# A change to a kernel

A Trainium2 kernel in raw Bass for eight cores. Each change is traced through the code before it is run; then its result is given, and at the end why.

## The inputs

From the reference program:

~~~python
D_MODEL = 2048
BATCH = 4
SEQ = 2048
DEPTH = 1
DEC_BATCH = 128
DEC_SEQ = 4
PAST_LEN = 16384
PAGE_SIZE = 128
POOL_WINDOWS = (2, 4, 8, 16)
N_POOL_GROUPS = len(POOL_WINDOWS)
D_POOL = D_MODEL // 2
POOL_GROUP = D_POOL // N_POOL_GROUPS
POOL_BUF = max(POOL_WINDOWS) - 1
N_HEADS = 4
HEAD_QK = D_MODEL // (2 * N_HEADS)
HEAD_V = D_MODEL // N_HEADS
MLSTM_CHUNK = 64
D_FF = ((8 * D_MODEL // 3 + 255) // 256) * 256
PLE_DIM = 256
EPS = 1e-6
kernel_name = 'hybrid_pool_mlstm_decoder_step'
def setup_inputs(seed: int = 0) -> dict:
    key = jax.random.key(seed)
    ks = jax.random.split(key, 32)
    def nrm(k, shape, scale=1.0):
        return jax.random.normal(k, shape, jnp.float32) * scale
    H, K, V = N_HEADS, HEAD_QK, HEAD_V
    n_in = D_POOL + 2 * H * K + 2 * H * V + 2 * H + 2 * D_MODEL
    return {
        'x_prompt': nrm(ks[0], (BATCH, SEQ, D_MODEL)),
        'x_sample': nrm(ks[1], (DEC_BATCH, DEC_SEQ, D_MODEL)),
        'p_prompt': nrm(ks[2], (DEPTH, BATCH, SEQ, PLE_DIM)),
        'p_sample': nrm(ks[3], (DEPTH, DEC_BATCH, DEC_SEQ, PLE_DIM)),
        'state_pool': nrm(ks[4], (DEPTH, DEC_BATCH, POOL_BUF, D_POOL)),
        'state_C': nrm(ks[5], (DEPTH, DEC_BATCH, H, K, V), 0.5),
        'state_n': nrm(ks[6], (DEPTH, DEC_BATCH, H, K), 0.5),
        'state_m': nrm(ks[7], (DEPTH, DEC_BATCH, H)),
        'g_pre_mix': 1.0 + nrm(ks[8], (DEPTH, D_MODEL), 0.05),
        'w_in': nrm(ks[9], (DEPTH, D_MODEL, n_in), D_MODEL ** -0.5),
        'b_i': nrm(ks[10], (DEPTH, H), 0.1),
        'b_f': jnp.linspace(3.0, 6.0, H, dtype=jnp.float32)[None, :] + nrm(ks[11], (DEPTH, H), 0.1),
        'w_pool_grp': nrm(ks[12], (DEPTH, N_POOL_GROUPS, POOL_GROUP, POOL_GROUP), POOL_GROUP ** -0.5),
        's_pool': 1.0 + nrm(ks[13], (DEPTH, D_POOL), 0.1),
        'g_head': 1.0 + nrm(ks[14], (DEPTH, H, V), 0.05),
        'w_pa': nrm(ks[15], (DEPTH, D_POOL, D_MODEL), D_POOL ** -0.5),
        'w_pb': nrm(ks[16], (DEPTH, H * V, D_MODEL), (H * V) ** -0.5),
        'w_out': nrm(ks[17], (DEPTH, D_MODEL, D_MODEL), D_MODEL ** -0.5),
        'g_post_mix': 1.0 + nrm(ks[18], (DEPTH, D_MODEL), 0.05),
        'g_pre_ffn': 1.0 + nrm(ks[19], (DEPTH, D_MODEL), 0.05),
        'w_gate': nrm(ks[20], (DEPTH, D_MODEL, D_FF), D_MODEL ** -0.5),
        'w_up': nrm(ks[21], (DEPTH, D_MODEL, D_FF), D_MODEL ** -0.5),
        'w_down': nrm(ks[22], (DEPTH, D_FF, D_MODEL), D_FF ** -0.5),
        'g_post_ffn': 1.0 + nrm(ks[23], (DEPTH, D_MODEL), 0.05),
        'w_ple': nrm(ks[24], (DEPTH, PLE_DIM, D_MODEL), PLE_DIM ** -0.5),
        'w_ple_gate': nrm(ks[25], (DEPTH, D_MODEL, D_MODEL), D_MODEL ** -0.5),
    }
~~~

## The kernel

This version passes the check below. Parts that the changes do not touch are left out, as marked.

~~~python
import concourse.bass as bass
import concourse.mybir as mybir
import contextlib
import numpy as np
from concourse.bass_utils import run_bass_kernel_spmd
F32 = mybir.dt.float32
BF16 = mybir.dt.bfloat16
ALU = mybir.AluOpType
AF = mybir.ActivationFunctionType
AX = mybir.AxisListType
DM = 2048
NPFX = 1024
# ... lines 13 to 34 left out
    def up(self, name, *event, by=1):
        self.n[name] = self.n.get(name, 0) + by
        self.value_of[(name, *event)] = self.n[name]
        return self.sem(name), by
    def landed(self, name, *event):
        return self.up(name, *event, by=16)
    def at(self, name, *event):
        return self.sem(name), self.value_of.get((name, *event), 1)
# ... lines 43 to 71 left out
class Pace:
    def __init__(self, gen, rate):
        self.gen, self.rate, self.acc = gen, rate, 0.0
    def tick(self):
        self.acc += self.rate
        while self.acc >= 1.0:
            self.acc -= 1.0
            next(self.gen, None)
    def rest(self):
        for _ in self.gen:
            pass
def flat(t):
    return t.rearrange("p a b -> p (a b)")
# ... lines 85 to 142 left out
        L.ps = ps
        L.x = din("x", [NPFX + T, DM])
        L.xT_in = din("xT", [48, 128, 368])
        L.pT_in = din("pT", [3, 128, 736])
        L.posh = din("posh", [1, HALO])
        L.spoolT = din("spoolT", [4, 128, 2 * NSEQ * 20])
        L.sC = din("sC", [NSEQ, 4, 256, 512])
        L.snT = din("snT", [4, 128, 32])
        L.smT = din("smT", [1, 64])
        L.smP = din("smP", [4, NSEQ])
        L.cst = din("cst", [128, NCONST])
        L.ghT_in = din("ghT", [128, 16])
        L.g_head = din("g_head", [1, 2048])
        L.wig_t = din("wig_t", [128, 128])
        L.wk_t = din("wk_t", [4, 128, 4096])
        L.wq_t = din("wq_t", [8, 128, 2048])
        L.wv_t = din("wv_t", [16, 128, 2048])
        L.wo_t = din("wo_t", [4, 128, 8192])
        L.wu_t = din("wu_t", [8, 128, 2048])
        L.wpool_t = din("wpool_t", [128, 2048])
        L.wmg_t = din("wmg_t", [16, 128, 7168])
        L.wout_t = din("wout_t", [16, 128, 2048])
        L.wgu_t = din("wgu_t", [44, 128, 4096])
        L.wdn_t = din("wdn_t", [16, 128, 5632])
        L.wpg_t = din("wpg_t", [16, 128, 2304])
        L.y_out = dout("y", [48, 128, 368])
        L.poolP = dout("poolP", [128, 120])
        L.CP = dout("CP", [4, 256, 512])
        L.nP = dout("nP", [128, 8])
        L.mP = dout("mP", [1, 4])
        L.poolS = dout("poolS", [4, 128, 480])
        L.CS = dout("CS", [NSEQ, 4, 256, 512])
        L.nS = dout("nS", [4, 128, 32])
        L.mS = dout("mS", [4, NSEQ])
        L.x1s = nc.dram_tensor("x1s", [3, 128, 16 * 368], F32).ap()
        L.fsc = nc.dram_tensor("fsc", [128, DN_KEPT * 368], F32).ap()
        A = L.A = Arena(big, SBUF_BYTES)
        B = Bump(A, 0, SBUF_BYTES)
        L.csb = B.alloc([128, NCONST], F32)
# ... lines 182 to 185 left out
        L.identF, L.tri, L.triS, L.onesS = take(128), take(128), take(64, 64), take(64, 64)
        L.selE, L.selT = take(17, 64), take(64, 16)
        L.gT, L.spT, L.bibc, L.bfbc = take(16), take(8), take(4), take(4)
        L.g1T, L.g2T, L.g3T = take(16), take(16), take(16)
        L.sel = L.selE[:, 0:16]
        L.identB = B.alloc([128, 128], BF16)
        L.onesF = B.alloc([128, 128], F32)
        L.onesB = B.alloc([128, 128], BF16)
        L.ghT = B.alloc([128, 16], F32)
        L.kts = B.alloc([64, 4, 256], BF16)
        L.vts2 = B.alloc([128, 4, 512], BF16)
        L.vts = L.vts2[0:64]
        L.mhalf = B.alloc([128, 1], F32)
        L.gst = B.alloc([128, 17, 16], F32)
        L.dmbS = B.alloc([64, 4], F32)
        L.bLS = B.alloc([64, 4], F32)
        L.mxrow = B.alloc([1, 64], F32)
        L.bLrow = B.alloc([1, 64], F32)
        L.mrun = B.alloc([1, 4], F32)
        L.emf = B.alloc([128, 4], F32)
        L.scr = B.alloc([128, 96], F32)
        L.ssz = B.alloc([128, 64], F32)
        L.wg = B.alloc([128, 16, 8], BF16)
        L.nZ = B.alloc([128, 4, 2], F32)
        L.emR = B.alloc([128, 64], F32)
        L.decR = B.alloc([128, 64], F32)
        L.dec_t = B.alloc([4, 64], F32)
        L.wkS = B.alloc([64, 4], F32)
        L.mnew_sm = B.alloc([16, 4], F32)
        L.mprevT = B.alloc([4, 16], F32)
        L.BD = B.alloc([4, 4, 16], F32)
        L.icnt = B.alloc([128, 4, HALO], F32)
        L.hT = B.alloc([128, 16, HALO + T], BF16)
        o_R1 = L.o_R1 = B.p
        L.bmT = B.alloc([128, 16, T], BF16)
        L.HnM = A.view(o_R1 + 1536, [128, 16, 8, 128], BF16)
        o_R3 = B.p
        L.kT = B.alloc([128, 8, T], BF16)
        L.aT = L.kT
        o_R2 = B.p
        L.wo_ = [B.alloc([128, 16, 512], BF16) for _ in range(2)]
        L.wkq = [A.view(o_R2 + i * 8192, [128, 16, 256], BF16) for i in range(4)]
        o_R4 = B.p
        L.qT = B.alloc([128, 2, 2, T], BF16)
        L.vtok = B.alloc([128, 9, 1024], BF16)
# ... lines 231 to 235 left out
        L.xbuf = [xst[XBUF[i]] for i in range(17)]
        PB = Bump(A, o_R5, o_END)
        L.hTP = PB.alloc([128, 16, NPFX], BF16)
        L.kP = PB.alloc([128, 8, 1024], BF16)
        L.xbf = [A.view(o_R3 + i * 4096, [128, DM], BF16) for i in range(2)]
        L.xjk = A.view(o_R3 + 8192, [128, DM], BF16)
        L.gbuf = A.view(o_R4 + 24576, [128, 9, 32], F32)
        L.pgst = A.view(o_R4 + 24576 + 1152, [128, 8, 4], F32)
        L.psT = [ps[:, i * 1024:(i + 1) * 1024].bitcast(BF16).rearrange("p (a b) -> p a b", a=16) for i in range(2)]
        LB = Bump(A, o_R5, o_END)
        L.Zst = LB.alloc([128, 2, 1024], F32)
        L.Zbf = LB.alloc([128, 2, 1024], BF16)
        L.nbf = LB.alloc([128, 2, 2], BF16)
        o_samp = LB.p
        L.Cb = [LB.alloc([128, 2, 2, 512], BF16) for _ in range(3)]
        L.qe = [LB.alloc([128, 2, 64], BF16) for _ in range(2)]
        L.qn = [LB.alloc([128, 2, 64], F32) for _ in range(2)]
        L.sgo_s = [LB.alloc([128, 4, 64], F32) for _ in range(2)]
        L.Sp_s = [LB.alloc([64, 64], BF16) for _ in range(2)]
        L.ebR = [LB.alloc([128, 64], F32) for _ in range(2)]
        L.ebD = LB.alloc([64, 64], F32)
        L.wkm = LB.alloc([64, 16], F32)
        L.wkmb = [LB.alloc([64, 16], BF16) for _ in range(2)]
        L.nsT = [LB.alloc([128, 2, 16], F32) for _ in range(2)]
        L.hN = LB.alloc([128, 4, 64], F32)
        L.hQ = LB.alloc([128, 4, 64], F32)
        L.dnR = LB.alloc([128, 64], F32)
        L.rsR = LB.alloc([128, 64], F32)
        o_samp_end = LB.p
        L.so = [LB.alloc([128, 512], F32) for _ in range(2)]
        L.bmb = [LB.alloc([128, 512], BF16) for _ in range(3)]
        L.Sp = [LB.alloc([128, 128], BF16) for _ in range(3)]
# ... lines 268 to 355 left out
    def bank(L, i, n=512):
        return L.ps[:, i * 512: i * 512 + n]
# ... lines 358 to 363 left out
def pe_program(pe, L, S):
# ... lines 365 to 431 left out
    def sample_scalars():
# ... lines 433 to 446 left out
        pe.matmul(tps[:, 432:496], L.onesF[0:4, :], flat(L.BD), start=True, stop=True).then_inc(*up("gate_pe", 16, "dec"))
# ... lines 448 to 482 left out
    ins.then_inc(*up("front_pe", "nZ"))
# ... lines 484 to 490 left out
    for j in range(24):
# ... lines 492 to 495 left out
        if j == 3:
            pe.wait_ge(*at("front_dve", "nZ"))
# ... lines 498 to 507 left out
    def sample_prep(h):
# ... lines 509 to 515 left out
        elif h == 2:
            pe.wait_ge(*at("sample_dve", 1, "rs"))
        else:
            pe.wait_ge(*at("sample_dve", h - 1, "Sp"))
            pe.wait_ge(*at("sample_dve", h - 1, "ebR"))
# ... lines 521 to 529 left out
        pe.wait_ge(*at("sample_dve", h, "ebD"))
# ... lines 531 to 536 left out
    def sample_units(v):
        h, s2 = v // 8, v % 8
        pe.wait_ge(*at("Cb%d" % (v % 3), v))
        if v % 8 == 0:
            pe.wait_ge(*at("sample_dve", h, "qn"))
            if h % 2 == 0:
                pe.wait_ge(*at("sample_dve", h + 1, "qn"))
                pe.wait_ge(*at("sample_act", h + 1, "kts"))
            else:
                pe.wait_ge(*at("sample_dve", h - 1, "rs"))
# ... lines 547 to 553 left out
    def sample_fin(h):
# ... lines 555 to 568 left out
        pe.wait_ge(*at("sample_dve", h, "n new"))
# ... lines 570 to 641 left out
    def to_features(pair, i):
        bps = bank(3)[:, 256:512].bitcast(BF16).rearrange("p (a b) -> p a b", b=128)
        pe.wait_ge(*at("step_dve", pair, "bm", i))
        pe.wait_ge(*at("step_dve", pair, "nZ", min(i + 1, 15)))
        if i >= 1:
            pe.wait_ge(*at("step_act", pair, "bmT", i - 1))
        for e4 in range(4):
            ins = pe.transpose(bps[:, e4, :], L.bmb[i % 3][:, e4 * 128:(e4 + 1) * 128], L.identB)
        ins.then_inc(*up("step_pe", pair, "bmT", i))
    def prompt(pair, side):
# ... lines 652 to 654 left out
        def scores(i):
            tt, hp = STEPS[i]
            h, t0 = pair * 2 + hp, tt * 128
            if i >= 1:
                pe.wait_ge(*at("step_dve", pair, "kw", i - 1))
# ... lines 660 to 677 left out
        def chunk(i):
# ... lines 679 to 682 left out
            pe.wait_ge(*at("step_dve", pair, "nbf", i - 2 if i >= 2 else -1))
            pe.wait_ge(*at("step_dve", pair, "Sp", i))
            pe.wait_ge(*at("step_dve", pair, "kw", i))
            if i >= 1:
                pe.wait_ge(*at("step_dve", pair, "nZ", i - 1))
            if i >= 2:
                pe.wait_ge(*at("step_act", pair, "bmT", i - 2))
            for dc in range(2):
                pe.matmul(D, L.qT[:, hp, dc, t0:t0 + 128], L.nbf[:, hp, dc:dc + 1], start=dc == 0, stop=False)
            pe.matmul(D, L.Sp[i % 3], L.onesB[:, 0:1], start=False, stop=True)
            for dc in range(2):
                ins = pe.matmul(un[:, dc:dc + 1], L.kw[i % 3][:, dc * 128:(dc + 1) * 128], L.onesB[:, 0:1], start=True, stop=True)
            ins.then_inc(*up("step_pe", pair, "den", i))
            pe.wait_ge(*at("step_act", pair, "Zbf", i - 2 if i >= 2 else -1))
            if i >= 1:
                pe.wait_ge(*at("step_dve", pair, "bm", i - 1))
            for dc in range(2):
                pe.matmul(N, L.qT[:, hp, dc, t0:t0 + 128], L.Zbf[:, hp, dc * 512:(dc + 1) * 512], start=dc == 0, stop=False)
            pe.matmul(N, L.Sp[i % 3], v, start=False, stop=True).then_inc(*up("step_pe", pair, "num", i))
            if i >= 1:
                pe.wait_ge(*at("step_dve", pair, "Z", i - 1))
            for dc in range(2):
                ins = pe.matmul(bank(5 + dc), L.kw[i % 3][:, dc * 128:(dc + 1) * 128], v, start=True, stop=True)
# ... lines 706 to 709 left out
        for i in range(16):
# ... lines 711 to 719 left out
            side.tick()
# ... lines 721 to 735 left out
    nu = 0
    def free_u(nu):
        if nu < 2:
            pe.wait_ge(*at("step_act", 1, "so", 14 + nu))
        elif nu == 2:
            pe.wait_ge(*at("step_dve", 1, "bm", 15))
        elif nu == 3:
            pe.wait_ge(*at("step_act", 1, "bmT", 15))
        elif nu >= 4:
            pe.wait_ge(*at("pool_act", "bank", nu - 4))
    def mix(g, banks, nu):
        for c in (2 * g, 2 * g + 1):
            for t0, n in CH:
                if g:
                    free_u(nu)
                elif nu >= 4:
                    pe.wait_ge(*at("pool_act", "mix 0", nu - 4))
                b_ = bank(banks[nu % 4], n)
# ... lines 754 to 758 left out
                ins.then_inc(*up("pool_pe", "bank" if g else "mix 0", nu))
                nu += 1
        return nu
    side.rate = 0.6
    for k, c in enumerate(U_ORDER):
        pe.wait_ge(*at(U_IN[k % 5], "u", k))
        for t0 in (0, 368, 736):
            free_u(nu)
            for kc in range(16):
                ins = pe.matmul(bank(ub[nu % 4], 368), L.wur[k % 5][:, kc, :], L.hT[:, kc, t0:t0 + 368],
                                start=kc == 0, stop=kc == 15)
            ins.then_inc(*up("pool_pe", "bank", nu))
            if nu == 1:
                to_features(1, 15)
            nu += 1
            side.tick()
        if c % 2 == 1 and k >= 3:
            if k == 3:
                pe.wait_ge(*at("wpl"))
            nu = mix(c // 2 + 1, ub, nu)
    side.rest()
    it = 0
    for c in range(16):
        w = L.wmg[c % 2]
# ... lines 783 to 797 stand in the diff
                ins = pe.matmul(pgb, w[:, 16 + kc, :], L.hT[:, kc, HALO + t0:HALO + t0 + n], start=kc == 0, stop=kc == 15)
            ins.then_inc(*up("merge_pe", "gb", it))
            if it == 0:
                mix(0, (4, 5, 6, 7), 0)
            if it >= 2:
                pe.wait_ge(*at("merge_dve", "ya", it - 2))
            for kc in range(16):
                ins = pe.matmul(pyb, w[:, 40 + kc, :], L.bmT[:, kc, t0:t0 + n], start=kc == 0, stop=kc == 15)
            ins.then_inc(*up("merge_pe", "yb", it))
            if it == 0:
                pe.wait_ge(*at("pool_act", "mix 0", 5))
            for kc in range(8):
                ins = pe.matmul(pya, w[:, 32 + kc, :], L.aT[:, kc, t0:t0 + n], start=kc == 0, stop=kc == 7)
            ins.then_inc(*up("merge_pe", "ya", it))
# ... lines 812 to 818 left out
    def norm2(c, pb):
        column_sums(c, "acc2", L.acc2[:, 0, 0:CH[c][1]], pb)
    for c in range(3):
        t0, n = CH[c]
        for q in range(8):
            m = c * 8 + q
            bb = (0, 2, 6)[m % 3]
            if q == 1 and c > 1:
                norm2(c - 2, 5)
            if q == 0:
                pe.wait_ge(*at("merge_dve", "mg", 45 + c))
            if m == 0:
                pe.wait_ge(*at("merge_act", "b", 46))
            if m in (1, 2):
                pe.wait_ge(*at("merge_dve", "ya", 45 + m))
            if m >= 3:
                pe.wait_ge(*at("out_act", "y", m - 3))
            pe.wait_ge(*at("wout%d" % q))
            for j in range(2):
                for kc in range(16):
                    ins = pe.matmul(bank(bb + j, n), L.wot[2 * q + j][:, kc, :], L.mgT[:, kc, t0:t0 + n], start=kc == 0, stop=kc == 15)
            ins.then_inc(*up("out_pe", "y", m))
            if c > 0 and q == 0:
                norm1(c - 1, 4)
    def state_updates():
        yield
        for u in range(64):
            pe.wait_ge(*at("state_dve", "kw", u))
            if u >= 1:
                pe.wait_ge(*at("state_dve", "C", u - 1))
            for dc in range(2):
                ins = pe.matmul(bank(6 + dc), L.kwm[u % 3][:, dc * 128:(dc + 1) * 128], L.vts2[:, u // 16, :], start=True, stop=True)
# ... lines 851 to 853 left out
    for it, (fc, c) in enumerate(GU_SEQ):
        w = L.wgu[gu_slot(fc)]
        t0, n = CH[c]
        bb = (it % 3) * 2
# ... lines 858 to 866 left out
        for half in range(2):
            for kc in range(16):
                if it == GU_FIRST[c] and half == 0 and kc % 2 == 0:
                    pe.wait_ge(*at("out_act", "h2T", c, kc // 2))
                ins = pe.matmul(bank(bb + half, n), w[:, 16 * half + kc, :], L.h2T[c][:, kc, :], start=kc == 0, stop=kc == 15)
# ... lines 872 to 879 left out
        if it >= 12:
            if it == 12:
                pe.wait_ge(*at("out_dve", "rs2", 2))
            side.tick()
    side.rest()
    def norm3(c):
        n = CH[c][1]
        pe.wait_ge(*at("down_dve", "acc", DN_LAST[c]))
        if c == 0:
            pe.wait_ge(*at("state_dve", "C", 63))
# ... lines 890 to 905 left out
    for it, (b, c) in enumerate(PL_SEQ):
        t0, n = CH[c]
        bb = (it % 3) * 2
        pg, pp = bank(bb, n), bank(bb + 1, n)
# ... lines 910 to 927 left out
def act_program(act, L, S):
# ... lines 929 to 1031 left out
    def sample_prep(h):
# ... lines 1033 to 1035 left out
        if h >= 2:
            act.wait_ge(*at("sample_dve", h - 2, "bmT"))
        act.activation(L.sgo_s[hp], ops, AF.Sigmoid).then_inc(*up("sample_act", h, "sgo"))
# ... lines 1039 to 1043 left out
    def sample_fin(h):
        act.wait_ge(*at("sample_dve", h, "hN"))
        act.activation(L.hQ, L.hN, AF.Square).then_inc(*up("sample_act", h, "hQ"))
        yield
        act.wait_ge(*at("sample_dve", h, "rs"))
# ... lines 1049 to 1059 left out
    def projections(pair, banks, side):
        nb = len(banks)
        j = 0
        for i in range(12):
            if i < 4:
                for t0, n in CH:
                    if j % 2 == 0:
                        act.wait_ge(*at("proj_pe", pair, j))
                        if pair == 1 and j == 0:
                            act.wait_ge(*at("step_pe", 0, "kv", 15))
                            act.wait_ge(*at("sample_dve", 1, "qn"))
                        act.copy(L.qT[:, i // 2, i % 2, t0:t0 + n], bank(banks[j % nb], n)).then_inc(*up("proj_act", pair, j))
                    j += 1
                    if side:
                        side.tick()
            else:
                hp, c = (i - 4) // 4, (i - 4) % 4
                cs = slice(hp * 512 + c * 128, hp * 512 + (c + 1) * 128)
                for t3 in range(3):
# ... lines 1079 to 1087 left out
                    if side:
                        side.tick()
                j += 1
                if side:
                    side.tick()
    def prompt(pair, side):
        bps = bank(3)[:, 256:512].bitcast(BF16).rearrange("p (a b) -> p a b", b=128)
        act.wait_ge(*at("proj_dve", pair, 43))
        act.copy(flat(L.Zbf), flat(L.Zst)).then_inc(*up("step_act", pair, "Zbf", -1))
        def sigmoid_o(i):
            act.wait_ge(*at("step_pe", pair, "o", i))
            if i >= 2:
                act.wait_ge(*at("step_dve", pair, "bm", i - 2))
            act.activation(L.so[i % 2], bank(i % 2), AF.Sigmoid).then_inc(*up("step_act", pair, "so", i))
        def norm_and_state(i):
# ... lines 1103 to 1105 left out
            act.wait_ge(*at("step_dve", pair, "d4", i))
            if i >= 3:
                act.wait_ge(*at("step_pe", pair, "bmT", i - 3))
# ... lines 1109 to 1111 left out
            if tt < 7:
                act.wait_ge(*at("step_dve", pair, "Z", i))
                act.copy(L.Zbf[:, hp, :], L.Zst[:, hp, :]).then_inc(*up("step_act", pair, "Zbf", i))
        def to_features(i):
            tt, hp = STEPS[i]
            h = pair * 2 + hp
            act.wait_ge(*at("step_pe", pair, "bmT", i))
            if pair == 0 and i == 0:
                act.wait_ge(*at("pair_dve", "H moved"))
            act.copy(L.bmT[:, h * 4:(h + 1) * 4, tt * 128:(tt + 1) * 128], bps).then_inc(*up("step_act", pair, "bmT", i))
        sigmoid_o(0)
        for i in range(16):
# ... lines 1124 to 1126 left out
            side.tick()
# ... lines 1128 to 1139 left out
    nu = 0
    def mix(g, banks, nu):
        for c in (2 * g, 2 * g + 1):
            for t0, n in CH:
                act.wait_ge(*at("pool_pe", "bank" if g else "mix 0", nu))
                act.mul(L.aT[:, c, t0:t0 + n], bank(banks[nu % 4], n), L.spT[:, c:c + 1]).then_inc(
                    *up("pool_act", "bank" if g else "mix 0", nu))
                nu += 1
        return nu
    side.rate = 0.6
    for k, c in enumerate(U_ORDER):
        for t0 in (0, 368, 736):
            act.wait_ge(*at("pool_pe", "bank", nu))
# ... lines 1153 to 1155 left out
            act.copy(L.uT[(c // 2) % 2][:, c % 2, t0:t0 + 368], bank(ub[nu % 4], 368)).then_inc(*up("pool_act", "bank", nu))
            nu += 1
            side.tick()
        if c % 2 == 1 and k >= 3:
            nu = mix(c // 2 + 1, ub, nu)
    side.rest()
    it = 0
    for c in range(16):
        for t0, n in ((0, 512), (512, 512), (1024, 64)):
            bb = (it % 2) * 4
            if it == 0:
                mix(0, (4, 5, 6, 7), 0)
            act.wait_ge(*at("merge_pe", "ga", it))
            if it == 0:
# ... lines 1170 to 1176 stand in the diff
    def rsqrt(dst, which, c):
        act.wait_ge(*at("out_dve", which, c))
        act.activation(dst, dst, AF.Ln).then_inc(*up("out_act", which, c, "ln"))
        act.wait_ge(*at("out_act", which, c, "ln"))
        act.activation(dst, dst, AF.Exp, scale=-0.5).then_inc(*up("out_act", which, c))
    def residual(c, q):
        t0, n = CH[c]
        place = X1_AT[c * 8 + q]
        xv = L.x1b[place][:, :, 0:n]
        act.wait_ge(*at("out_dve", "x1", c, q))
        if q == 0:
            if c > 0:
                act.wait_ge(*at("out_pe", "acc2", c - 1))
            act.activation(L.acc2[:, :, 0:n], xv, AF.Square).then_inc(*up("out_act", "sq2", c, q))
        else:
            if q >= 3:
                act.wait_ge(*at("out_dve", "acc2", c, q - 2))
            act.activation(L.sqb[q % 2][:, :, 0:n], xv, AF.Square).then_inc(*up("out_act", "sq2", c, q))
        act.dma_start(out=L.x1s[c][:, 2 * q * n:(2 * q + 2) * n].rearrange("p (a n) -> p a n", a=2), in_=xv).then_inc(
            *landed(X1_OUT[c * 8 + q], c, q))
        if (c, q) == (2, 0):
            act.wait_ge(*at("x1s late", 1, 7))
        for j in range(2):
            k = 2 * q + j
            ins = act.mul(L.h2T[c][:, k, :], xv[:, j, :], L.g2T[:, k:k + 1])
        ins.then_inc(*up("out_act", "h2T", c, q))
    for c in range(3):
        n = CH[c][1]
        for q in range(8):
            m = c * 8 + q
            bb = (0, 2, 6)[m % 3]
            pv = L.ps[:, bb * 512:(bb + 2) * 512].rearrange("p (a b) -> p a b", a=2)[:, :, 0:n]
            if c > 0:
                if q == 0:
                    rsqrt(L.rs1[:, 0:CH[c - 1][1]], "rs1", c - 1)
                else:
                    if q == 1 and c > 1:
                        rsqrt(L.rs2[c - 2][:, 0:CH[c - 2][1]], "rs2", c - 2)
                    residual(c - 1, q - 1)
                    if q == 7:
                        residual(c - 1, 7)
# ... lines 1218 to 1229 left out
    for it, (fc, c) in enumerate(GU_SEQ):
        n = CH[c][1]
        if it == 1:
            rsqrt(L.rs1[:, 0:CH[2][1]], "rs1", 2)
            rsqrt(L.rs2[1][:, 0:CH[1][1]], "rs2", 1)
        if it == 11:
            rsqrt(L.rs2[2][:, 0:CH[2][1]], "rs2", 2)
# ... lines 1237 to 1246 stand in the diff
        act.activation(dst, dst, AF.Ln).then_inc(*up("down_act", "ln", c))
        act.wait_ge(*at("down_act", "ln", c))
        act.activation(dst, dst, AF.Exp, scale=-0.5).then_inc(*up("down_act", "rs3", c))
    def features(c, b):
# ... lines 1251 to 1282 left out
    for it, (b, c) in enumerate(PL_SEQ):
# ... lines 1284 to 1291 left out
        act.activation(L.sg[it % 4][:, 0:n], bank((it % 3) * 2, n), AF.Sigmoid).then_inc(*up("ple_act", it))
# ... lines 1293 to 1295 left out
def dve_program(dve, L, S):
# ... lines 1297 to 1302 left out
    dve.memset(flat(L.gst), 0.0).then_inc(*up("front_dve", "zeros"))
    dve.memset(flat(L.vts2[64:128]), 0.0).then_inc(*up("front_dve", "vts zero"))
# ... lines 1305 to 1457 left out
    dve.wait_ge(*at("front_pe", "nZ"))
    dve.tensor_copy(flat(L.nZ), bank(3, 8)).then_inc(*up("front_dve", "nZ"))
# ... lines 1460 to 1477 left out
    def sample_prep(h):
# ... lines 1479 to 1485 left out
        dve.tensor_tensor(q4(L.qe[hp]), q4(L.qT[:, hp, :, NM:T]), em4, ALU.mult).then_inc(*up("sample_dve", h, "qe"))
        dve.wait_ge(*at("gate_act", 16, "wkS"))
        dve.tensor_scalar(L.wkm, L.sel, L.wkS[:, h:h + 1], None, ALU.mult).then_inc(*up("sample_dve", h, "wkf"))
        dve.wait_ge(*at("sample_dve", h, "wkf"))
        dve.tensor_copy(L.wkmb[hp], L.wkm).then_inc(*up("sample_dve", h, "wkm"))
# ... lines 1491 to 1496 left out
        dve.tensor_copy(L.ebR[hp], mb7[:, 192:256]).then_inc(*up("sample_dve", h, "ebR"))
        dve.tensor_copy(L.vts[:, h, :], L.vtok[0:64, 8, hp * 512:(hp + 1) * 512]).then_inc(*up("sample_dve", h, "vts"))
        dve.wait_ge(*at("sample_dve", h, "qe"))
# ... lines 1500 to 1503 left out
    def sample_fin(h):
# ... lines 1505 to 1509 left out
        dve.tensor_tensor(L.dnR, D, L.ebR[hp], ALU.max).then_inc(*up("sample_dve", h, "d0"))
        dve.wait_ge(*at("sample_dve", h, "d0"))
        dve.scalar_tensor_tensor(L.dnR, D, -1.0, L.dnR, ALU.mult, ALU.max).then_inc(*up("sample_dve", h, "d1"))
        dve.wait_ge(*at("sample_dve", h, "d1"))
        dve.reciprocal(L.dnR, L.dnR).then_inc(*up("sample_dve", h, "d2"))
        dve.wait_ge(*at("sample_dve", h, "d2"))
        dve.tensor_tensor(L.hN, NT, L.dnR.unsqueeze(1).broadcast_to([128, 4, 64]), ALU.mult).then_inc(*up("sample_dve", h, "hN"))
        dve.tensor_tensor(nv, nv, L.decR[:, h * 16:(h + 1) * 16].unsqueeze(1).broadcast_to([128, 2, 16]), ALU.mult).then_inc(
            *up("sample_dve", h, "n dec"))
        dve.wait_ge(*at("sample_dve", h, "n dec"))
        dve.tensor_tensor(flat(nv), flat(nv), npn, ALU.add).then_inc(*up("sample_dve", h, "n new"))
        yield
        dve.wait_ge(*at("sample_pe", h, "sq"))
        dve.tensor_scalar(L.rsR, mb7[:, 352:416], 1.0 / 512, EPS, ALU.mult, ALU.add).then_inc(*up("sample_dve", h, "rs"))
        dve.wait_ge(*at("sample_act", h, "hQ"))
        dve.wait_ge(*at("sample_pool", h, "sgo"))
        dve.tensor_tensor(L.hN, L.hN, L.sgo_s[hp], ALU.mult).then_inc(*up("sample_dve", h, "h o"))
        dve.wait_ge(*at("sample_dve", h, "h o"))
        dve.wait_ge(*at("sample_act", h, "rs"))
        dve.tensor_tensor(L.bmT[:, h * 4:(h + 1) * 4, NM:T], L.hN, L.rsR.unsqueeze(1).broadcast_to([128, 4, 64]), ALU.mult).then_inc(
# ... lines 1530 to 1538 left out
    def projections(pair, banks, side):
        nb = len(banks)
        j = 0
        for i in range(12):
            if i < 4:
                for t0, n in CH:
# ... lines 1545 to 1548 left out
                    if side:
                        side.tick()
            else:
                hp, c = (i - 4) // 4, (i - 4) % 4
                cs = slice(hp * 512 + c * 128, hp * 512 + (c + 1) * 128)
                for t3 in range(3):
# ... lines 1555 to 1563 left out
                    if side:
                        side.tick()
                dve.wait_ge(*at("proj_pe", pair, j))
                if pair == 1 and i == 4:
                    for k in range(2):
                        dve.wait_ge(*at("CP%d" % k, 0))
                dve.tensor_copy(L.Zst[:, hp, :].rearrange("p (d e) -> p d e", d=2)[:, :, c * 128:(c + 1) * 128],
                                bank(banks[j % nb], 256).rearrange("p (d e) -> p d e", d=2)).then_inc(*up("proj_dve", pair, j))
                j += 1
                if side:
                    side.tick()
    def prompt(pair, side):
# ... lines 1576 to 1579 left out
        dve.tensor_copy(L.nbf, L.nZ[:, pair * 2:pair * 2 + 2, :]).then_inc(*up("step_dve", pair, "nbf", -1))
        def scores(i):
# ... lines 1582 to 1586 left out
            dve.scalar_tensor_tensor(L.Sp[i % 3], mA[:, 0:128], L.gst[:, slot, h:h + 1], L.tri, ALU.mult, ALU.mult).then_inc(
                *up("step_dve", pair, "Sp", i))
            dve.tensor_scalar(L.kw[i % 3], ktr[:, 0:256], L.gst[:, slot, 4 + h:5 + h], None, ALU.mult).then_inc(
                *up("step_dve", pair, "kw", i))
        def chunk(i):
# ... lines 1592 to 1596 left out
            dve.tensor_scalar(d3, D, L.gst[:, slot, 8 + h:9 + h], None, ALU.max).then_inc(*up("step_dve", pair, "d3", i))
            dve.wait_ge(*at("step_dve", pair, "d3", i))
            dve.scalar_tensor_tensor(d3, D, -1.0, d3, ALU.mult, ALU.max).then_inc(*up("step_dve", pair, "d3b", i))
            dve.wait_ge(*at("step_dve", pair, "d3b", i))
            dve.reciprocal(d4, d3).then_inc(*up("step_dve", pair, "d4", i))
            dve.scalar_tensor_tensor(L.nZ[:, h, :], L.nZ[:, h, :], dec, un, ALU.mult, ALU.add).then_inc(
                *up("step_dve", pair, "nZ", i))
            dve.wait_ge(*at("step_pe", pair, "kv", i))
            dve.wait_ge(*at("step_act", pair, "Zbf", i - 2 if i >= 2 else -1))
            Z = L.Zst[:, hp, :]
            dve.scalar_tensor_tensor(Z, Z, dec, L.ps[:, 5 * 512:7 * 512], ALU.mult, ALU.add).then_inc(
                *up("step_dve", pair, "Z", i))
            if tt < 7:
                dve.wait_ge(*at("step_dve", pair, "nZ", i))
                dve.tensor_copy(L.nbf[:, hp, :], L.nZ[:, h, :]).then_inc(*up("step_dve", pair, "nbf", i))
            else:
                dve.wait_ge(*at("step_dve", pair, "Z", i))
                dve.wait_ge(*at("gate_act", "emf"))
                dve.tensor_scalar(Z, Z, L.emf[:, h:h + 1], None, ALU.mult).then_inc(*up("step_dve", pair, "C out", hp))
                dve.tensor_scalar(L.nZ[:, h, :], L.nZ[:, h, :], L.emf[:, h:h + 1], None, ALU.mult).then_inc(
                    *up("step_dve", pair, "n out", hp))
        scores(0)
        scores(1)
        for i in range(16):
# ... lines 1621 to 1625 left out
            dve.scalar_tensor_tensor(L.bmb[i % 3], N, col(i, 4), L.so[i % 2], ALU.mult, ALU.mult).then_inc(
                *up("step_dve", pair, "bm", i))
            side.tick()
# ... lines 1629 to 1642 left out
    side.rest()
    side = Pace(samples(1), 0.75)
    prompt(1, side)
    dve.wait_ge(*at("pool_dve", "cnt", 0))
    def window_means(k, c):
# ... lines 1648 to 1653 stand in the diff
        dve.tensor_copy(e[:, j, :, 15:19], u[:, HALO + NM:HALO + T].rearrange("p (s j) -> p s j", j=4)).then_inc(
            *up("pool_dve", "ext", c))
        cur, step, bi = u[:, 0:HALO + NM], 1, 0
        while step < w:
            nxt = L.sab[bi]
            if step > 1:
                dve.wait_ge(*at("pool_dve", "sum", c, step // 2))
# ... lines 1661 to 1666 stand in the diff
        dve.wait_ge(*at("pool_dve", "head", c))
        if k >= 4:
            dve.wait_ge(*at("pool_pe", "bank", MIX_LAST[g + 2]))
        dve.tensor_tensor(z[:, 0:HALO], hd[:, 0:HALO], u[:, HALO:2 * HALO], ALU.subtract)
        dve.scalar_tensor_tensor(z[:, HALO:NM], cur[:, 2 * HALO:], 1.0 / w, u[:, 2 * HALO:HALO + NM], ALU.mult, ALU.subtract).then_inc(
# ... lines 1672 to 1677 left out
            dve.tensor_tensor(nxt[:, :, step:19], cur[:, :, step:19], cur[:, :, 0:19 - step], ALU.add).then_inc(
                *up("pool_dve", "esum", c, step))
            cur, step, bi = nxt, step * 2, bi ^ 1
        dve.wait_ge(*at("pool_dve", "esum", c, w // 2))
        dve.scalar_tensor_tensor(z[:, NM:T].rearrange("p (s j) -> p s j", j=4), cur[:, :, 15:19], 1.0 / w, e[:, j, :, 15:19],
# ... lines 1683 to 1690 stand in the diff
    for c in range(16):
        for t0, n in ((0, 512), (512, 512), (1024, 64)):
            bb = (it % 2) * 4
            sa, sb = L.sga[(it + 1) % 2][:, 0:n], L.sgb[(it + 1) % 2][:, 0:n]
            dve.wait_ge(*at("merge_pe", "yb", it))
# ... lines 1696 to 1702 stand in the diff
            dve.wait_ge(*at("merge_dve", "ya", it))
            dve.tensor_tensor(L.mgT[:, c, t0:t0 + n], sa, sb, ALU.add).then_inc(*up("merge_dve", "mg", it))
            it += 1
    def add1(c, q):
# ... lines 1707 to 1712 left out
    def add2(c, q):
        n = CH[c][1]
        a2 = L.acc2[:, :, 0:n]
        dve.wait_ge(*at("out_act", "sq2", c, q))
        if q >= 2:
            dve.wait_ge(*at("out_dve", "acc2", c, q - 1))
        dve.tensor_tensor(a2, a2, L.sqb[q % 2][:, :, 0:n], ALU.add).then_inc(*up("out_dve", "acc2", c, q))
    def fold(which, acc, c):
        n = CH[c][1]
        dve.wait_ge(*at("out_dve", which, c, 7))
        dve.tensor_tensor(acc[:, 0, 0:n], acc[:, 0, 0:n], acc[:, 1, 0:n], ALU.add).then_inc(*up("out_dve", which, c))
# ... lines 1724 to 1727 left out
    def residual(c, q):
        n = CH[c][1]
        m = c * 8 + q
        y, xv = L.yp[m % NYP][:, :, 0:n], L.x1b[X1_AT[m]][:, :, 0:n]
        dve.wait_ge(*at("out_act", "y", m))
        if q == 0:
            dve.wait_ge(*at("out_act", "rs1", c))
        for j in range(2):
            k = 2 * q + j
            ins = dve.scalar_tensor_tensor(y[:, j, :], y[:, j, :], L.g1T[:, k:k + 1], L.rs1[:, 0:n], ALU.mult, ALU.mult)
        ins.then_inc(*up("out_dve", "y", c, q))
        dve.wait_ge(*at("out_dve", "y", c, q))
        dve.wait_ge(*(at("xp late", 1, 7) if X1_AT[m] >= 3 else at(X1_IN[m], c, q)))
        dve.tensor_tensor(xv, y, xv, ALU.add).then_inc(*up("out_dve", "x1", c, q))
    for c in range(3):
        for q in range(8):
            if c > 0:
                if q == 0:
                    if c == 2:
                        add1(1, 7)
                    fold("acc1", L.acc1, c - 1)
                    if c == 2:
                        add2(0, 7)
                        fold("acc2", L.acc2, 0)
                    mean_eps(L.rs1, "rs1", "acc1", c - 1, 4)
                else:
                    if q == 1 and c > 1:
                        mean_eps(L.rs2[c - 2], "rs2", "acc2", c - 2, 5)
                    residual(c - 1, q - 1)
                    if q >= 2:
                        add1(c, q - 1)
                    if q >= 3:
                        add2(c - 1, q - 2)
                    if q == 7:
                        residual(c - 1, 7)
                        add2(c - 1, 6)
            elif q >= 1:
                add1(0, q)
    def state_updates():
# ... lines 1767 to 1776 left out
        for u in range(64):
            cf = flat(L.Cs[u % 3])
            dve.wait_ge(*at("state_pe", u))
            dve.wait_ge(*at("Cs%d" % (u % 3), "in", u))
            dve.scalar_tensor_tensor(cf, cf, L.decR[:, u:u + 1], L.ps[:, 6 * 512:8 * 512], ALU.mult, ALU.add).then_inc(
                *up("state_dve", "C", u))
# ... lines 1783 to 1791 left out
    for it, (fc, c) in enumerate(GU_SEQ):
        n = CH[c][1]
        bb = (it % 3) * 2
        if it == 0:
            add1(2, 7)
            fold("acc1", L.acc1, 2)
            add2(1, 7)
            fold("acc2", L.acc2, 1)
        if it == 1:
            mean_eps(L.rs1, "rs1", "acc1", 2, 6)
            mean_eps(L.rs2[1], "rs2", "acc2", 1, 7)
        if it == 11:
            mean_eps(L.rs2[2], "rs2", "acc2", 2, 7)
# ... lines 1805 to 1810 left out
        dve.tensor_tensor(s_, bank(bb, n), r_, ALU.mult).then_inc(*up("gu_dve", "gate", it))
        dve.wait_ge(*at("gu_pe", 1, it))
        dve.tensor_tensor(u_, bank(bb + 1, n), r_, ALU.mult).then_inc(*up("gu_dve", "up", it))
        dve.wait_ge(*at("gu_dve", "up", it))
        dve.wait_ge(*at("gu_act", it))
        if it == 12:
            for q in range(5, 8):
# ... lines 1818 to 1832 stand in the diff
    def mean_eps3(c):
        n = CH[c][1]
        dve.wait_ge(*at("down_pe", "acc3", c))
        if c > 0:
            dve.wait_ge(*at("down_dve", "f", c - 1, 15))
# ... lines 1838 to 1884 left out
def pool_program(pool, L, S):
# ... lines 1886 to 1888 left out
    def key_load(q):
        pool.dma_start(out=flat(L.wkq[q]), in_=L.wk_t[q]).then_inc(*landed("wk%d" % q, 0))
# ... lines 1891 to 1903 left out
    pool.dma_start(out=flat(L.wg), in_=L.wig_t).then_inc(*landed("wig"))
# ... lines 1905 to 1913 left out
    def ring_load(pair, i):
        s = i % L.nring[pair]
        pool.dma_start(out=flat(L.ring_of[pair][s]), in_=L.q_or_v(pair, i)).then_inc(*landed("ring%d" % s, pair, i))
    def wo_load(pair, k):
# ... lines 1918 to 1923 left out
        pool.dma_start(out=flat(L.wo_[hp][:, part * 8:(part + 1) * 8, :]), in_=L.wo_t[h][:, part * 4096:(part + 1) * 4096]).then_inc(
            *landed("wo%d%d" % (hp, part), h))
    def state_load(v):
# ... lines 1927 to 1929 left out
        for k in range(2):
            pool.dma_start(out=L.Cb[v % 3][:, k], in_=L.sC[2 * s2 + k, h].rearrange("(dc p) e -> p dc e", p=128)).then_inc(
# ... lines 1932 to 1949 left out
    def projections(pair, pre, side):
        nr = L.nring[pair]
        for i in range(pre, nr):
            if pair == 0 and i == 0:
                pool.wait_ge(*at("front_pe", "nZ"))
                pool.wait_ge(*at("front_dve", "halo"))
            if pair == 1:
                pool.wait_ge(*(at("step_pe", 0, "kv", 15), at("step_act", 0, "bmT", 15))[i - 4])
# ... lines 1958 to 1968 left out
    def prompt(pair, side):
# ... lines 1970 to 1977 left out
        for i in range(16):
# ... lines 1979 to 1985 left out
            pool.wait_ge(*at("step_dve", pair, "d4", i))
# ... lines 1987 to 1997 left out
            if pair == 1 and i == 14:
# ... lines 1999 to 2001 left out
                pool.dma_start(out=flat(L.wpl), in_=L.wpool_t).then_inc(*landed("wpl"))
    def u_load(k):
        pool.dma_start(out=flat(L.wur[k % 5]), in_=L.wu_t[U_ORDER[k]]).then_inc(*landed(U_IN[k % 5], "u", k))
# ... lines 2005 to 2023 left out
    for k, c in enumerate(U_ORDER):
# ... lines 2025 to 2027 left out
        if k == 1:
            pool.wait_ge(*at("step_act", 1, "bmT", 15))
        if 1 <= k < 5:
            part = slice((k - 1) * 1792, k * 1792)
            pool.dma_start(out=flat(L.wmg[0])[:, part], in_=L.wmg_t[0][:, part]).then_inc(*landed("wmg0", 0))
# ... lines 2033 to 2035 left out
        pool.wait_ge(*at("pool_act", "bank", U_EVAC[3 * k + 2]))
# ... lines 2037 to 2043 left out
    def out_load(b):
        pool.dma_start(out=flat(L.wot[b]), in_=L.wout_t[b]).then_inc(*landed("wout%d" % (b // 2)))
# ... lines 2046 to 2049 left out
    pool.dma_start(out=flat(L.wmg[1]), in_=L.wmg_t[1]).then_inc(*landed("wmg1", 1))
    for c in range(16):
        if c + 2 < 16:
            pool.wait_ge(*at("merge_pe", "ya", 3 * c + 2))
            pool.dma_start(out=flat(L.wmg[c % 2]), in_=L.wmg_t[c + 2]).then_inc(*landed("wmg%d" % (c % 2), c + 2))
        if c == 4:
            pool.wait_ge(*at("sample_dve", 3, "bmT"))
            for k in range(2):
                pool.wait_ge(*at("ns%d" % k, "out", 2 + k))
                pool.wait_ge(*at("CP%d" % k, 1))
        if 4 <= c < 13:
            out_load(c - 4)
        if c == 14:
            pool.wait_ge(*at("merge_pe", "ya", 44))
            for b in range(9, 12):
                out_load(b)
    pool.wait_ge(*at("merge_pe", "ya", 47))
    for b in range(12, 15):
        out_load(b)
    pool.wait_ge(*at("merge_dve", "mg", 47))
    out_load(15)
    def gu_load(fc):
        for k in range(4):
            part = slice(k * 1024, k * 1024 + 1024)
            pool.dma_start(out=flat(L.wgu[gu_slot(fc)])[:, part], in_=L.wgu_t[fc][:, part]).then_inc(
# ... lines 2075 to 2082 left out
    def down_load(b):
        for k in range(4):
            part = slice(k * 1408, k * 1408 + 1408)
            pool.dma_start(out=flat(L.wdt[b % 4])[:, part], in_=L.wdn_t[b][:, part]).then_inc(*landed("wdn%d" % (b % 4), b))
# ... lines 2087 to 2098 left out
    def ple_load(b):
        for k in range(2):
            part = slice(k * 1152, k * 1152 + 1152)
            pool.dma_start(out=flat(L.wpt[b % 6])[:, part], in_=L.wpg_t[b][:, part]).then_inc(*landed("wpt%d" % (b % 6), b))
# ... lines 2103 to 2117 left out
def sp_program(sp, L, S):
# ... lines 2119 to 2125 left out
    sp.dma_start(out=flat(L.icnt)[:, 0:HALO], in_=L.posh.partition_broadcast(128).rearrange("p a b -> p (a b)")).then_inc(
# ... lines 2127 to 2137 left out
    def samples(pair):
        for h in (pair * 2, pair * 2 + 1):
# ... lines 2140 to 2144 left out
            sp.dma_start(out=flat(L.nsT[hp]), in_=L.snT[h]).then_inc(*landed("ns%d" % hp, "in", h))
            yield
            yield
        for h in (pair * 2, pair * 2 + 1):
            for _ in range(8):
                yield
            sp.wait_ge(*at("sample_dve", h, "n new"))
# ... lines 2152 to 2157 stand in the diff
            "p a b -> p (a b)")).then_inc(*landed("gh", pair))
# ... lines 2159 to 2168 stand in the diff
    side.rate = 12.0 / 42
    for _ in range(44):
        side.tick()
# ... lines 2172 to 2179 stand in the diff
        if c % 2 == 0:
            if g == 3:
                sp.wait_ge(*at("step_pe", 1, "kv", 15))
                sp.wait_ge(*at("sample_dve", 3, "qn"))
            if g < 2:
# ... lines 2185 to 2190 stand in the diff
            sp.wait_ge(*at("pool_pool", "psst", c))
            sp.dma_start(out=L.poolS[g], in_=flat(L.psst)).then_inc(*landed("poolS", g))
    side.rest()
    sp.dma_start(out=L.poolP, in_=flat(L.ppst)).then_inc(*landed("poolP"))
    def x1_load(m):
        c, q, place, last = m // 8, m % 8, X1_AT[m], X1_LAST[m]
        if m == 0:
            sp.wait_ge(*at("merge_pe", "ya", 47))
# ... lines 2199 to 2204 left out
    def state_in(u):
        sp.dma_start(out=L.Cs[u % 3], in_=L.sC[u % 16, u // 16].rearrange("(dc p) e -> p dc e", p=128)).then_inc(
            *landed("Cs%d" % (u % 3), "in", u))
    def state_updates():
# ... lines 2209 to 2212 left out
        for u in range(64):
            sp.wait_ge(*at("state_dve", "C", u))
            sp.dma_start(out=L.CS[u % 16, u // 16].rearrange("(dc p) e -> p dc e", p=128), in_=L.Cs[u % 3]).then_inc(
# ... lines 2216 to 2221 left out
    for it in range(len(GU_SEQ)):
        if 1 <= it < 6:
            x1_load(18 + it)
        if it >= 12:
            side.tick()
# ... lines 2227 to 2239 left out
    def x2_loads(c):
        n = CH[c][1]
        sp.wait_ge(*at("down_pe", "f", DN_SEQ.index((15, c))))
        for q in range(4):
# ... lines 2244 to 2247 left out
            sp.dma_start(out=flat(L.x2c[c][:, 4 * q:4 * q + 4, :]), in_=L.x1s[c][:, 4 * q * n:(4 * q + 4) * n]).then_inc(
# ... lines 2249 to 2262 left out
    for k in range(2):
        sp.wait_ge(*at("ns%d" % k, "out", 2 + k))
        sp.wait_ge(*at("CP%d" % k, 1))
# ... lines 2266 to 2418 left out
~~~

## The check

Each version is built for the chip and then run in the instruction-level simulator with its race detector on. The run must end, and the outputs must be finite and agree with the reference within bounds. A version can fail by a data race, a semaphore race, a deadlock, NaN or inf, wrong values, a read of memory that it has not written, or a refusal by the build. The simulator fills memory that was never written with NaN and refuses most reads of bytes that still belong to an earlier tile.

## Change 1, to the kernel above

~~~diff
--- before.py
+++ after.py
@@ -783,15 +783,15 @@
         pe.wait_ge(*at("wmg%d" % (c % 2), c))
         for t0, n in ((0, 512), (512, 512), (1024, 64)):
             bb = (it % 2) * 4
-            pga, pgb, pya, pyb = (bank(bb + k, n) for k in range(4))
-            if it == 0:
-                pe.wait_ge(*at("pool_act", "bank", nu - 1))
-                pe.wait_ge(*at("sample_dve", 3, "bmT"))
+            pya, pgb, pga, pyb = (bank(bb + k, n) for k in range(4))
             if it >= 2:
                 pe.wait_ge(*at("merge_act", "a", it - 2))
             for kc in range(16):
                 ins = pe.matmul(pga, w[:, kc, :], L.hT[:, kc, HALO + t0:HALO + t0 + n], start=kc == 0, stop=kc == 15)
             ins.then_inc(*up("merge_pe", "ga", it))
+            if it == 0:
+                pe.wait_ge(*at("pool_act", "bank", nu - 1))
+                pe.wait_ge(*at("sample_dve", 3, "bmT"))
             if it >= 2:
                 pe.wait_ge(*at("merge_act", "b", it - 2))
             for kc in range(16):
@@ -1170,7 +1170,7 @@
                 act.wait_ge(*at("pool_pool", "psst", 1))
             if it >= 2:
                 act.wait_ge(*at("merge_dve", "mg", it - 2))
-            act.activation(L.sga[(it + 1) % 2][:, 0:n], bank(bb, n), AF.Sigmoid).then_inc(*up("merge_act", "a", it))
+            act.activation(L.sga[(it + 1) % 2][:, 0:n], bank(bb + 2, n), AF.Sigmoid).then_inc(*up("merge_act", "a", it))
             act.wait_ge(*at("merge_pe", "gb", it))
             act.activation(L.sgb[(it + 1) % 2][:, 0:n], bank(bb + 1, n), AF.Sigmoid).then_inc(*up("merge_act", "b", it))
             it += 1
@@ -1237,10 +1237,8 @@
         s_ = L.sil[it % 2][:, 0:n]
         act.wait_ge(*at("gu_dve", "gate", it))
         act.activation(s_, s_, AF.Silu).then_inc(*up("gu_act", it))
-        if 1 <= it < 8:
+        if 1 <= it < 9:
             residual(2, it - 1)
-            if it == 7:
-                residual(2, 7)
     def rsqrt3(c):
         dst = L.rs3[:, 0:CH[c][1]]
         act.wait_ge(*at("down_dve", "rs3", c))
@@ -1648,6 +1646,8 @@
         g, j = c // 2, c % 2
         w = WINDOW[g]
         u, z, e = L.uT[g % 2][:, j, :], L.zT[g % 2][:, j, :], L.ext[g % 2]
+        side.tick()
+        side.tick()
         for t3 in range(3):
             dve.wait_ge(*at("pool_act", "bank", U_EVAC[3 * k + t3]))
         dve.wait_ge(*at("ext%d" % (g % 2), g))
@@ -1661,6 +1661,7 @@
             dve.tensor_tensor(nxt[:, step:], cur[:, step:], cur[:, 0:HALO + NM - step], ALU.add).then_inc(
                 *up("pool_dve", "sum", c, step))
             cur, step, bi = nxt, step * 2, bi ^ 1
+        side.tick()
         hd = L.sab[bi]
         dve.wait_ge(*at("pool_dve", "sum", c, w // 2))
         dve.tensor_tensor(hd[:, 0:HALO], cur[:, HALO:2 * HALO], L.icnt[:, g, :], ALU.mult).then_inc(*up("pool_dve", "head", c))
@@ -1683,8 +1684,6 @@
                                  ALU.mult, ALU.subtract).then_inc(*up("pool_dve", "z", c))
     side.rate = 0.6
     for k, c in enumerate(U_ORDER):
-        for _ in range(3):
-            side.tick()
         window_means(k, c)
     side.rest()
     it = 0
@@ -1696,7 +1695,7 @@
             dve.wait_ge(*at("merge_act", "b", it))
             dve.tensor_tensor(sb, sb, bank(bb + 3, n), ALU.mult).then_inc(*up("merge_dve", "yb", it))
             dve.wait_ge(*at("merge_pe", "ya", it))
-            dve.tensor_tensor(sa, sa, bank(bb + 2, n), ALU.mult).then_inc(*up("merge_dve", "ya", it))
+            dve.tensor_tensor(sa, sa, bank(bb, n), ALU.mult).then_inc(*up("merge_dve", "ya", it))
             if it == 0:
                 dve.wait_ge(*at("pool_pool", "ppst", 1))
                 dve.wait_ge(*at("pool_pool", "psst", 1))
@@ -1818,15 +1817,13 @@
                 dve.wait_ge(*at(X1_OUT[16 + q], 2, q))
             dve.wait_ge(*at("out_act", "h2T", 2, 7))
         dve.tensor_tensor(L.actc[c][:, fc, :], s_, u_, ALU.mult).then_inc(*up("gu_dve", "act", it))
-        if 1 <= it < 8:
+        if 1 <= it < 9:
             residual(2, it - 1)
             if it >= 3:
                 add2(2, it - 2)
-            if it == 7:
-                residual(2, 7)
-                add2(2, 6)
-                add2(2, 7)
-                fold("acc2", L.acc2, 2)
+        if it == 9:
+            add2(2, 7)
+            fold("acc2", L.acc2, 2)
         if it >= 12:
             side.tick()
     side.rest()
@@ -2152,6 +2149,11 @@
             sp.dma_start(out=L.nS[h], in_=flat(L.nsT[h % 2])).then_inc(*landed("ns%d" % (h % 2), "out", h))
             yield
             yield
+    def state_out(h):
+        pair, hp = h // 2, h % 2
+        sp.wait_ge(*at("step_dve", pair, "C out", hp))
+        sp.dma_start(out=L.CP[h].rearrange("(dc p) e -> p dc e", p=128),
+                     in_=L.Zst[:, hp, :].rearrange("p (d e) -> p d e", d=2)).then_inc(*landed("CP%d" % hp, pair))
     def prompt(pair, side):
         sp.wait_ge(*at("proj_pe", pair, PROJ_LAST[10]))
         sp.dma_start(out=flat(L.gh), in_=L.g_head[:, pair * 1024:(pair + 1) * 1024].partition_broadcast(128).rearrange(
@@ -2159,10 +2161,8 @@
         for i in range(16):
             tt, hp = STEPS[i]
             h = pair * 2 + hp
-            if tt == 7:
-                sp.wait_ge(*at("step_dve", pair, "C out", hp))
-                sp.dma_start(out=L.CP[h].rearrange("(dc p) e -> p dc e", p=128),
-                             in_=L.Zst[:, hp, :].rearrange("p (d e) -> p d e", d=2)).then_inc(*landed("CP%d" % hp, pair))
+            if tt == 7 and pair == 0:
+                state_out(h)
             side.tick()
     side = Pace(samples(0), 0.75)
     prompt(0, side)
@@ -2172,8 +2172,6 @@
     side.rest()
     side = Pace(samples(1), 0.75)
     prompt(1, side)
-    sp.wait_ge(*at("step_dve", 1, "n out", 1))
-    sp.dma_start(out=L.nP, in_=flat(L.nZ)).then_inc(*landed("out"))
     side.rate = 0.6
     for k, c in enumerate(U_ORDER):
         g = c // 2
@@ -2185,6 +2183,11 @@
                 sp.wait_ge(*at("pool_dve", "z", 2 * g + 5))
                 sp.wait_ge(*at("pool_pool", "psst", 2 * g + 5))
             sp.dma_start(out=L.ext[g % 2].rearrange("p a b c -> p (a b c)"), in_=L.spoolT[g]).then_inc(*landed("ext%d" % (g % 2), g))
+        if k == 2:
+            sp.wait_ge(*at("step_dve", 1, "n out", 1))
+            sp.dma_start(out=L.nP, in_=flat(L.nZ)).then_inc(*landed("out"))
+            state_out(2)
+            state_out(3)
         for _ in range(3):
             side.tick()
         if c % 2 == 1:
~~~

### Trace

1. The diff, hunk by hunk.
   - PE merge: `pga` moves from bank `bb` to `bb+2`, and `pya` from `bb+2` to `bb`. At `it == 0` the waits on `pool_act bank nu-1` and `sample_dve 3 bmT` move below the first gate's matmuls.
   - ACT merge: the sigmoid "a" reads `bb+2`.
   - ACT gate/up loop: `residual(2, it-1)` runs for it 1..8, without the extra call at it 7.
   - DVE `window_means`: three `side.tick()` calls move inside it, two before its waits and one before `head`.
   - DVE merge: the "ya" product reads `bank(bb)`.
   - DVE gate/up loop: residuals run for it 1..8, and `add2(2, 7)` and the fold move to it 9.
   - SP: `state_out(h)` is factored out. For pair 1 the `CP` stores and the `nP` store move to k = 2 of the u loop.

2. Bank roles inside the merge. For it 0, bb = 0: ya is bank 0, gb bank 1, ga bank 2, yb bank 3. For it 1, bb = 4: ya 4, gb 5, ga 6, yb 7. ACT reads `bank(bb + 2, n)` for "a" and `bank(bb + 1, n)` for "b". DVE reads `bank(bb + 3, n)` for "yb" and now `bank(bb, n)` for "ya". All consumers agree with the producers, so no value is crossed.

3. Reuse of these banks at it >= 2. Before ga, PE waits `at("merge_act", "a", it - 2)`, and "a" is the ACT read of bank bb+2. Before gb it waits `merge_act b it-2`. Before yb it waits `merge_dve ya it-2`; DVE issues yb before ya, and ya is also the read of bank bb, which the later ya matmuls overwrite. A middle trip, it = 20, bb = 0: ga into bank 2 needs a 18, which read bank 2; ya into bank 0 needs ya 18, which read bank 0. Each wait matches its bank.

4. First trip at bank 2. Does an older reader remain when ga 0 is written before the moved wait? nu ends at 24 + 18 = 42. The last `free_u(41)` waits for evacuation 37; evacuations 38 to 41 are awaited only by the moved line. Evacuation 38 uses `ub[2]`. Whether `ub[2]` is bank 2 stands in an omitted line: `free_u(2)` waits `bm 15`, the reader of N, whose bank is also omitted. If bank 2 belongs to the samples instead, PE's sample finish may already order it. This place cannot be settled from the printed lines.

5. it = 1, bb = 4. `mix(0, (4, 5, 6, 7), 0)` writes banks 4, 5, 6, 7, 4, 5. It stands after ga 0 and gb 0, and therefore after the moved waits. PE then waits `at("pool_act", "mix 0", 5)` before ya 0, so ga 1 into bank 6 follows every mix 0 evacuation. That is ordered.

6. Last trips and the phase that follows. The merge has 16 * 3 = 48 trips, it 0..47. it 46 has bb = 0, it 47 has bb = 4. The next writer of banks 0 and 1 is the output projection at m = 0: `bb = (0, 2, 6)[m % 3]` gives 0, with matmuls into `bank(bb + j, n)` for j = 0, 1.
   - Its waits are `at("merge_dve", "mg", 45 + c)`, which is mg 45, then `at("merge_act", "b", 46)`, then `wout0`.
   - m = 1 writes banks 2 and 3 and waits `merge_dve ya 46`. m = 2 writes 6 and 7 and waits `ya 47`.
   
   These waits fit the old roles. Bank 0 used to be ga 46, read by ACT "a" 46, which stands before "b" 46 in ACT's FIFO; bank 2 was ya 46.

7. Is bank 0 still protected after the swap? Bank 0 now holds ya of it 46, read by DVE in `dve.tensor_tensor(sa, sa, bank(bb, n), ALU.mult).then_inc(*up("merge_dve", "ya", it))` with it = 46. The write at m = 0 needs an order after ya 46. Candidates, one at a time:
   - mg 45 comes one trip before ya 46 in DVE's queue, so it does not cover it.
   - b 46 is an ACT increment. ACT waited `merge_dve mg 44` and `merge_pe gb 46` for it, nothing later from DVE.
   - PE's own waits at it 47 are a 45, b 45 and ya 45.
   - `wout0` belongs to blocks 0 and 1, loaded by Pool at c = 4 and c = 5, long before it 46.
   
   The waits for mg 46 (at c = 1) and ya 46 (at m = 1) are both later on PE. Lines 812 to 818 are not printed; they lie between the loop body and `norm2`. The printed waits leave the pair unordered.

8. What follows on the machine. DVE at trip 46 must do yb 46, wait for `merge_pe ya 46`, then read bank 0 (n = 512). PE after ya 46 runs it 47 with n = 64, 40 short matmuls, and may begin m = 0 as soon as b 46 and mg 45 hold. Both touch bank 0 on all 128 partitions. The Trainium skill's PSUM page says that a TensorE write and a VectorE read of one bank and quadrant at the same time raise PSUM_COLLISION, and that the hardware does not arbitrate. Even without simultaneity, `start=True` at kc = 0 would replace the ya sums. The absence of an ordering edge does not depend on the schedule.

9. The gate/up hunks. ACT calls `residual(2, 0..7)` at it 1..8 and DVE does the same. DVE's add2 runs q = 1..6 at it 3..8 and q = 7 at it 9, each once and in order, with the fold after it. At it 11 `mean_eps` for rs2 2 follows the fold. DVE's wait at it 12 on `h2T 2 7` is met by ACT's it 8 work. PE needs h2T 2 first at `GU_FIRST[2]`, which is not printed; only a value of exactly 8 would newly cycle. The wait at it 12 on `rs2 2` suggests later, but does not prove it.

10. SP hunks. `state_out(2)` and `state_out(3)` use the same `C out` waits and the same `landed("CP%d" % hp, 1)` events as before, and `nP` keeps its `n out` wait. Pool's `CP%d, 1` waits come at merge c == 4, after SP's k = 2, so no printed cycle appears. The new tick positions in `window_means` keep DVE's queue in one order, and the sab reads remain behind the `sum` waits that follow the tick.

11. Weighing. The bank 2 question of step 4 and the `GU_FIRST` question are open on omitted lines. The bank 0 finding rests on printed waits alone: the swap changed bank 0's last reader from ACT to DVE, while m = 0 still waits for ACT. The forecast is an unordered PE write against a DVE read of PSUM bank 0 at the merge's end, reported as a data race.

Verdict before the run: it fails with a data race (chance of passing: 6 in 100).

### Result

The version failed with a data race.

~~~text
PsumBankConflict: PSUM bank conflict (core 0): PE WRITE(ps) and the earlier DVE READ(ps) both use PSUM bank 0, partitions 0-31, and nothing orders them: the earlier instruction is DVE instruction #873 and engine PE is only synchronized with DVE instructions through #871.
Prior Instruction I-23619 : DVE TensorTensor out=[dt.float32@big_set+38072:[[53200, 128], [1, 512]]] in=[dt.float32@big_set+38072:[[53200, 128], [1, 512]], dt.float32@ps_set:[[4096, 128], [1, 512]]] op=AluOpType.mult  update:S[merge_dve]++1
Current Instruction I-11237 :  PE Matmult out=[dt.float32@ps_set:[[4096, 128], [1, 352]]] in=[dt.bfloat16@big_set+50544:[[106400, 128], [1, 352]], dt.bfloat16@big_set+79216:[[106400, 128], [1, 128]]] start_tensor_calc=True stop_tensor_calc=False tile_size=(128, 128) tile_position=(0, 0) 
~~~

## Trying a fix

Step 7 found this fault. DVE #873 is the product "ya" 46 reading bank 0; PE's 352-column write is the first output matmul at m = 0. Sync through #871 fits mg 45, two DVE instructions before it. The repair is a wait for ya 46 there; b 46 stays for bank 1.

~~~diff
--- before.py
+++ after.py
@@ -830,4 +830,5 @@
             if m == 0:
                 pe.wait_ge(*at("merge_act", "b", 46))
+                pe.wait_ge(*at("merge_dve", "ya", 46))
             if m in (1, 2):
                 pe.wait_ge(*at("merge_dve", "ya", 45 + m))
~~~

DVE's ya 46 needs only PE matmuls that stand before m = 0, so the new wait closes bank 0 without a cycle. Banks 2, 3, 6 and 7 keep their waits for ya 46 and ya 47. The rs2 2 scale made at it 11 puts GU_FIRST[2] likely at 11 or later. Left open are the later CP stores against unprinted reuse of Zst, and the unprinted PE place that consumes the fold now made at it 9. Chance of passing: 83 in 100.

The patched version passed the check.

The run confirms that the wait for ya 46 before m = 0 supplies the missing order, and that the change's other hunks pass together; none was tested alone, and the patched version was not run on a chip. The patch cures the fault. At m = 1 the same wait is now redundant. Placing GU_FIRST[2] was a guess, marked "likely".

## Why change 1 failed

A quadrant of a bank may be rewritten only after that quadrant's last reader, and a wait on one engine's semaphore covers another engine's read only if that increment follows the read. Before the change bank 0 held `pga`, whose last reader was ACT's "a"; that stands before "b" in ACT's queue, so the wait for `b` 46 protected it. The swap made DVE the last reader, and "b" comes before DVE's ya product.

A chip could be harmed, by the Trainium skill's PSUM page: a TensorE write and a VectorE read at once in one bank and quadrant raise `PSUM_COLLISION`, without arbitration.

The trace in hindsight. The forecast was right, and step 7 decided it; steps 2 and 6, on the bank roles and the old reader, hold. One number is false: step 8 says "40 short matmuls" for it 47, but the loops make 16 for ga, 16 for gb, 16 for yb and 8 for ya, 56; the finding does not need it. Step 4 left bank 2 open on omitted lines (`ub`); the patched version leaves those moved waits where they are and passes, so that doubt closes for the simulator. Step 9's `GU_FIRST` doubt closes likewise, since the patched version keeps those hunks and its run ends. Step 7 also rested on unprinted lines 812 to 818, which the message shows held no wait that orders the pair.

To carry over. When a change swaps PSUM banks inside a loop, check the first writer of each bank in the following phase against the bank's new last reader and engine, since waits placed there were chosen for the old roles.
